# A change to a kernel

A Trainium2 kernel in raw Bass. Each change is traced through the code before it is run; then its result is given, and at the end why.

## The inputs

From the reference program:

~~~python
D_MODEL = 1024
BATCH = 1
SEQ = 256
DEPTH = 1
ATTN_HEADS = 8
ATTN_KV_GROUPS = 2
HEAD_DIM = 64
IDX_HEADS = 4
IDX_DIM = 64
TOPK_MAX = 256
Q_BLOCK = 128
NUM_BUCKETS = 32
MAX_DISTANCE = 128
HGRN_HEADS = 4
HGRN_DIM = 128
HGRN_CHUNK = 64
CONV_W = 512
CONV_K = 3
D_FF = 4 * D_MODEL
ATTN_W = ATTN_HEADS * HEAD_DIM
KV_W = ATTN_KV_GROUPS * HEAD_DIM
HGRN_W = HGRN_HEADS * HGRN_DIM
N_BRANCH = 3
EPS = 1e-6
SPLITS = (ATTN_W, KV_W, KV_W,
          IDX_HEADS * IDX_DIM, IDX_DIM, IDX_HEADS,
          HGRN_W, HGRN_W, HGRN_W, HGRN_W,
          CONV_W, CONV_W, CONV_W,
          N_BRANCH * D_MODEL)
D_IN_PROJ = sum(SPLITS)
DEPTH_2 = 2
CHUNK = 64
QBLOCK = 128
H_FOX = 8
H_CHK = 8
N_LEFT_CHUNKS = 8
BAND = (N_LEFT_CHUNKS + 1) * CHUNK
REL_CLIP = 256
N_REL = CHUNK - 1 + REL_CLIP + 1
FORGET_BIAS = 3.0
H_SB = 8
H_MLA = 8
Q_LORA = 384
KV_LORA = 256
NOPE_DIM = 64
ROPE_DIM = 32
V_DIM = 64
ROPE_THETA = 10000.0
D_FF_2 = 4 * D_MODEL
N_EVEN = (DEPTH_2 + 1) // 2
def setup_inputs(seed=0):
    out = dict(first_inputs(seed))
    for name, value in second_inputs(seed + 1).items():
        if name != "x":
            out[name + "_2"] = value
    return out
def setup_inputs(seed=0):
    import zlib
    import numpy as np
    out = dict(_drawn_inputs(seed))
    spreads = {}
    factors = {'q_norm_g': 8.0,
     'k_norm_g': 8.0,
     'hgrn_norm_g': 8.0,
     'ln_mlp_g': 3.003,
     'norm_mix_2': 2.672,
     'rel_bias_2': 4.986,
     'q_norm_2': 8.0,
     'kv_norm_2': 7.033}
    for name, (base, spread) in spreads.items():
        noise = np.random.default_rng([zlib.crc32(name.encode()), seed]).standard_normal(out[name].shape)
        drawn = base * np.exp(spread * noise) if base else spread * noise
        out[name] = __import__('jax').numpy.asarray(drawn.astype(out[name].dtype))
    for name, factor in factors.items():
        out[name] = (out[name] * factor).astype(out[name].dtype)
    return out
~~~

## The kernel

This version passes the check below. Parts that the changes do not touch are left out, as marked.

~~~python
from contextlib import ExitStack
import concourse.bass as bass
import numpy as np
from concourse import mybir
F32 = mybir.dt.float32
F32R = mybir.dt.float32r
I32 = mybir.dt.int32
ALU = mybir.AluOpType
ACT = mybir.ActivationFunctionType
AX = mybir.AxisListType
P = 128
S = 256
TT = S // P
D = 1024
KT = D // P
UNIT = 1024
RAW = 4
RING = 8
LEAD = 6
EPS = 1e-6
NEG = -1e30
TAKEN = -3e38
FF = 4096
GROUP = 512
PAIRS = (FF // GROUP - 2) // 2
NG = FF // GROUP
HALVES = 2 * NG
HB = 32
# ... lines 29 to 45 left out
    for name, kind, cols in (("aq", "T", 512), ("akv", "T", 260), ("iqk", "F", 384), ("hf", "F", 512),
                             ("hq", "F", 512), ("hi", "T", 512), ("cc", "F", 512), ("ch", "F", 512),
                             ("cb", "F", 512), ("hg", "T", 512)):
# ... lines 49 to 54 left out
    for name, kind, cols in (("fa", "F", 128), ("fq", "F", 512), ("fk", "F", 512), ("fv", "T", 512),
                             ("bv", "T", 512), ("bq", "F", 512), ("bk", "F", 512)):
# ... lines 57 to 61 left out
    for name, kind, cols, nkt in (("sq", "F", 512, KT), ("sk", "F", 512, KT), ("cq", "T", 384, KT),
                                  ("ckv", "T", 288, KT), ("sv", "T", 512, KT), ("uq0", "T", 512, 3),
                                  ("uq1", "T", 256, 3), ("kn", "T", 512, 2), ("vn", "T", 512, 2)):
# ... lines 65 to 77 left out
G_Q, G_K, G_CONV, G_CQ, G_CKV, G_H, G_BF = 48, 49, 50, 62, 65, 67, 68
# ... lines 79 to 81 left out
for _ in range(4):
# ... lines 83 to 89 left out
ARENA = 20744
def model(nc, stream, const, small, pos, relb, rb2, gfin, x_in, scratch, decay, out):
    with ExitStack() as ctx:
# ... lines 93 to 95 left out
        def sem(name):
            if name not in sems:
                sems[name] = ctx.enter_context(nc.semaphore(name))
            return sems[name]
# ... lines 100 to 110 left out
        stat = sb("stat", [P, 256])
        posi = sb("posi", [P, TT], I32)
        arena = sb("arena", [P, ARENA])
        ps = ctx.enter_context(nc.psum_tensor("ps", [P, 8, 512], F32))
        W0, W1, W2, W3 = 4, 5, 6, 7
# ... lines 116 to 125 left out
        def cs(col, n=P):
# ... lines 127 to 169 left out
        gbc = arena[:, 5120:6144]
# ... lines 171 to 198 left out
        qTm = c3(arena[:, 0:2048], a=8)
# ... lines 200 to 205 left out
        junk = qTd.rearrange("p a b -> p (a b)")[:, 0:512]
        kTm = c3(arena[:, 2048:4096], a=8)
        ss = stat[:, 240:244]
        posf = stat[:, 0:2]
        rs = stat[:, 2:4]
        nt = stat[:, 4:6]
        st20 = stat[:, 8:28]
        rs20 = stat[:, 28:48]
        nt20 = stat[:, 48:68]
        mx = stat[:, 68:84]
        nmx = stat[:, 84:100]
        sums = stat[:, 100:116]
        rsum = stat[:, 116:132]
        top8 = stat[:, 132:140]
        wi = stat[:, 140:148].rearrange("p (a b) -> p a b", a=TT)
        g8 = stat[:, 148:149]
        cnq = stat[:, 150:166]
        hdT = stat[:, 200:232]
        bias1 = stat[:, 255:256]
# ... lines 225 to 238 left out
        for n in JOBS:
            pair_of[n] = c % 2
            c += {"M": HALVES, "O": 2}.get(JOBS[n]["kind"], 1)
        la_at = [[(W2 + k // 2, (k % 2) * S) for k in range(3)], [(W2, k * S) for k in range(2)]]
        latent = [[y[:, 1, 0:3, :] for y in Y], [h[:, 0:2, :] for h in hT]]
        G_LAT = (G_CQ, G_CKV)
# ... lines 245 to 262 left out
        steps_ab[29, 0] = [(2, 9)]
        steps_cd = {(24 + n // 2, n % 2): [(3, n)] for n in range(8)}
        steps_cd[24, 0] = [(3, -1), (3, 0)]
        steps_cd[28, 0] = [(3, 8)]
        steps_cd[29, 0] = [(3, 9)]
# ... lines 268 to 273 stand in the diff
            for t in range(TT):
                sp.dma_start(x[:, t, :], x_in[t * P:(t + 1) * P, :]).then_inc(sem(f"x_in{t}"), 16)
            sp.dma_start(cst[:, 0:P], const[:, 0:P]).then_inc(sem("id_in"), 16)
            sp.dma_start(sml[:], small).then_inc(sem("id_in"), 16)
            def load(slot, u):
                sp.dma_start(raw[:, slot, :], stream[u, :, :]).then_inc(sem(f"ld{slot}"), 16)
            def loads(first, last):
                for u in range(first, min(last, -(-first // RAW) * RAW)):
                    sp.wait_ge(sem("lo_done"), u - RAW + 1)
                    load(u % RAW, u)
                first = min(last, -(-first // RAW) * RAW)
                whole = (last - first) // RAW
                if whole:
                    with sp.Fori(0, whole) as r:
                        for slot in range(RAW):
                            sp.wait_ge(sem("lo_done"), r * RAW + (first + slot - RAW + 1))
                            load(slot, r * RAW + (first + slot))
                for u in range(first + whole * RAW, last):
                    sp.wait_ge(sem("lo_done"), u - RAW + 1)
# ... lines 293 to 295 left out
            sp.dma_start(cst[:, P:N_CONST], const[:, P:N_CONST]).then_inc(sem("c_in"), 16)
            sp.dma_start(stat[0:32, 232:240], relb).then_inc(sem("relb_in"), 16)
            sp.dma_start(posi[:], pos).then_inc(sem("p_in"), 16)
# ... lines 299 to 301 left out
            sp.dma_start(Hank2, bass.AP(rb2.tensor, 0, [[1, P], [400, 8], [1, S]])).then_inc(sem("hank"), 16)
            fox = JOBS["fa"]["u0"] // RAW * RAW
            loads(mid_mlp0, fox + 16)
            sp.wait_ge(sem("fx_sum"), 1)
            sp.dma_start(decay, fsum).then_inc(sem("fx_out"), 16)
            loads(fox + 16, fox + 18)
            sp.wait_ge(sem("fx_out"), 16)
            sp.dma_start(bm[:, :, P:3 * P], bass.AP(decay.tensor, 0, [[0, P], [S, 8], [1, S]])).then_inc(sem("fx_all"), 16)
            loads(fox + 18, mid_mlp2)
            sp.dma_start(gbc, bass.AP(gfin.tensor, 0, [[0, P], [1, D]])).then_inc(sem("g_in"), 16)
            loads(mid_mlp2, UNITS)
            for t in range(TT):
# ... lines 314 to 320 stand in the diff
            def three(o, a, b, start, stop):
                pe.matmul(o, a[0], b[0], start=start, stop=False)
                pe.matmul(o, a[0], b[1], start=False, stop=False)
                return pe.matmul(o, a[1], b[0], start=False, stop=stop)
            def wsl(u, a, b):
                return whi[:, u % RING, a:b], wlo[:, u % RING, a:b]
            order = [n for n in JOBS]
            pairs = []
            for n in order:
# ... lines 330 to 336 left out
                elif k == "M":
                    pairs += [((n, h), ("m_sum", HALVES * int(n[3:]) + h + 1)) for h in range(HALVES)]
                else:
                    pairs += [((n, 0), None), ((n, 1), None)]
            idx = {n: i for i, (n, _) in enumerate(pairs)}
# ... lines 342 to 346 left out
            def unit(name, k, X, mid=None):
                j = JOBS[name]
                u = j["u0"] + k
                if k == 0:
                    j["bank"] = pair_free(name)
                pe.wait_ge(sem("lo_done"), u + 1)
                b = j["bank"]
                if j["kind"] == "F":
                    o = ps[:, b + k // 2, (k % 2) * S:(k % 2 + 1) * S]
                    for kt in range(KT):
                        if mid is not None and kt == KT // 2:
                            mid()
                        m = three(o, wsl(u, kt * P, (kt + 1) * P), X(kt), kt == 0, kt == KT - 1)
                else:
                    w = j["cols"]
                    kts = range(k * j["kpu"], min((k + 1) * j["kpu"], j["nkt"]))
                    for t in range(TT):
                        for kt in kts:
                            c = (kt - kts[0]) * w
                            m = three(ps[:, b + t, 0:w], X(kt, t), wsl(u, c, c + w), kt == 0, kt == j["nkt"] - 1)
# ... lines 367 to 371 left out
            def first_two(i, jobs):
                outs = []
                for no, (name, k) in enumerate(jobs):
                    j = JOBS[name]
                    if k == 0:
                        j["bank"] = pair_free(name)
                    outs.append((j["u0"] + k, ps[:, j["bank"] + k // 2, (k % 2) * S:(k % 2 + 1) * S], k == 0))
                for kts in (range(0, KT // 2), range(KT // 2, KT)):
                    for no, (u, o, opens) in enumerate(outs):
                        if kts.start == 0 and no == 1:
                            turn_x(2 * i, 1)
                        pe.wait_ge(sem("lo_done"), u + 1)
                        for kt in kts:
                            if no == 0 and kt % 2 == 0:
                                pe.wait_ge(sem("n_lo"), 8 * i + kt // 2 + 1)
                            a, b = wsl(u, kt * P, (kt + 1) * P), h_all(kt)
                            pe.matmul(o, a[0], b[0], start=opens and kt == 0, stop=kt == KT - 1, skip_group_check=True)
                            pe.matmul(o, a[0], b[1], start=False, stop=kt == KT - 1, skip_group_check=True)
                            m = pe.matmul(o, a[1], b[0], start=False, stop=kt == KT - 1, skip_group_check=True)
# ... lines 391 to 395 left out
            def y_of(slot):
                def f(kt, t):
                    c = slice(t * P, (t + 1) * P)
                    return Y[0][:, slot, kt, c], Y[1][:, slot, kt, c]
                return f
# ... lines 401 to 428 left out
            x_n = arena[:, 0:2048].rearrange("p (a b) -> p a b", a=TT)
# ... lines 430 to 583 left out
            def mlp(i):
                base = JOBS[f"mlp{i}"]["u0"]
                def up_first(u):
                    b = pair_free((f"mlp{i}", 0))
                    for kts in (range(0, KT // 2), range(KT // 2, KT)):
                        for k in range(2):
# ... lines 590 to 597 left out
                            pe.wait_ge(sem("lo_done"), u + k + 1)
# ... lines 599 to 603 left out
                def up(g, u, r=0):
                    if g == 0:
                        up_first(u)
                    for k in range(2 if g == 0 else 0, 4):
# ... lines 608 to 611 left out
                        elif k % 2 == 0:
                            pe.wait_ge(sem("m_sum"), r * 4 + (HALVES * i + half - 1))
# ... lines 614 to 618 left out
                        pe.wait_ge(sem("lo_done"), r * 16 + (u + k + 1))
# ... lines 620 to 623 left out
                def down(g, u, r=0):
                    for k in range(4):
                        if k < 2:
                            pe.wait_ge(sem("m_lo"), r * 4 + (HALVES * i + 2 * g + k + 1))
                        pe.wait_ge(sem("lo_done"), r * 16 + (u + k + 1))
                        half = k // 2
                        for t in range(TT):
                            for q in range(2):
                                kt = 2 * (k % 2) + q
                                m = three(ps[:, W0 + TT * half + t, :], y_of(g % 2)(kt, t),
                                          wsl(u + k, q * 512, (q + 1) * 512),
                                          g == 0 and kt == 0, g == NG - 1 and kt == 3)
                            if g == NG - 1 and k % 2 and t == 0:
                                m.then_inc(sem("acc"), 1)
# ... lines 638 to 643 stand in the diff
                with pe.Fori(0, PAIRS) as r:
# ... lines 645 to 651 stand in the diff
                kh, half, q = k // 4, (k // 2) % 2, k % 2
                if t == 0:
                    if k in (0, 2):
                        j[half] = pair_free((name, half))
                    pe.wait_ge(sem("lo_done"), u + 1)
                for kk in range(2):
                    kt = 2 * q + kk
                    m = three(ps[:, j[half] + t, :], y_of(kh)(kt, t), wsl(u, kk * 512, (kk + 1) * 512),
# ... lines 660 to 664 left out
            def out_job(name, i, a, plan, first):
                for k in range(4):
                    out_part(name, k, 0)
                    steps(plan, first + k, 0)
                    out_part(name, k, 1)
                    steps(plan, first + k, 1)
                pe.wait_ge(sem("y_lo"), Y_DONE[a] + 1)
                for k in (4, 5, 6):
                    out_part(name, k, 0)
                    steps(plan, first + k, 0)
# ... lines 675 to 680 left out
            def spread_rs(i):
                pe.wait_ge(sem("n_rs"), i)
                pe.wait_ge(sem("n_lo"), 8 * i + 4)
                for t in range(TT):
                    m = pe.matmul(ps[:, W3, t * P:(t + 1) * P], rs[:, t:t + 1].to_broadcast([P, P]), cs(C_ID),
# ... lines 686 to 707 left out
            for u, (name, k) in enumerate(seq):
# ... lines 709 to 715 left out
                if u == 5:
                    pe.wait_ge(sem("fx_sum"), 1)
                    for t in range(TT):
                        m = tr(ps[:, W0, 8 * t:8 * t + 8], fsum[:, t * P:(t + 1) * P], 8)
# ... lines 720 to 743 left out
            def sb_sums(p):
                for j in range(2):
                    pe.wait_ge(sem("sb_nl"), 2 * p + j + 1)
                    for n in (sbn_hi, sbn_lo):
                        pe.matmul(ps[:, W0 + j, 0:3 * P], nsuf_r, n[:, j, :], start=False, stop=True,
                                  skip_group_check=True)
                for j in range(2):
                    m = pe.matmul(ps[:, W0 + j, P:S], cs(C_NONE), sbn[:, j, S:S + P], start=False, stop=True,
                                  skip_group_check=True)
# ... lines 753 to 817 left out
        def _(act):
            link_no = [0]
            def link(i):
                link_no[0] += 1
                i.then_inc(sem("act_link"), 1)
                act.wait_ge(sem("act_link"), link_no[0])
# ... lines 824 to 830 left out
            def evac(name, dst, func=ACT.Copy, scale=1.0, wait=None, rows=None):
# ... lines 832 to 843 left out
                if rows is not None:
                    act.wait_ge(sem("n_rs"), rows)
                    act.activation(dst[:, 0, :], src[:, 0, :], func, scale=rs[:, 0:1])
                    act.activation(dst[:, 1, :], src[:, 1, :], func, scale=rs[:, 1:2]).then_inc(sem("evac"), 1)
                    return
                act.activation(dst, src, func, scale=scale).then_inc(sem("evac"), 1)
            def hi_x(i, b):
                act.wait_ge(sem("n_tr"), 4 * i + b + 1)
                for k in (2 * b, 2 * b + 1):
                    m = act.activation(hT[0][:, k, :], ps[:, W0 + b, (k % 2) * S:(k % 2 + 1) * S], ACT.Copy,
                                       scale=sml[:, GAIN[i] + k:GAIN[i] + k + 1])
                m.then_inc(sem("n_hi"), 1)
            def squares(i, half):
                for t in range(TT):
                    c = TT * half + t
                    act.wait_ge(sem("x_ok"), 4 * (i - 1) + c + 1)
                    act.activation(junk, x[:, t, half * 512:(half + 1) * 512], ACT.Square,
                                   accum_out=ss[:, c:c + 1]).then_inc(sem("n_ss"), 1)
                    act.wait_ge(sem("n_ss"), TT + 4 * (i - 1) + c + 1)
# ... lines 863 to 867 left out
            def rsqrt(r, v, ready, count, signal):
                act.wait_ge(sem(ready), count)
                link(act.activation(r, v, ACT.Ln))
                act.activation(r, r, ACT.Exp, scale=-0.5).then_inc(sem(signal), 1)
            def att_step(a, n):
                def exps(n):
# ... lines 874 to 879 left out
                    for j in range(2):
                        m = act.activation(Pb[:, n % 2, j * w:(j + 1) * w], Lb[:, n % 2, j * w:(j + 1) * w], ACT.Exp,
                                           bias=nmx[:, c + j:c + j + 1], accum_out=sums[:, c + j:c + j + 1])
                    m.then_inc(sem("att_exp"), 1)
                def copy(n):
# ... lines 885 to 889 left out
                    act.activation(PTb[:, n % 2, 0:w], ps[:, W2, 0:w], ACT.Copy).then_inc(sem("att_ptc"), 1)
# ... lines 891 to 900 left out
            def y_hi(no, slot):
                for b in range(2):
                    act.wait_ge(sem("y_tr"), 2 * no + b + 1)
                    m = act.activation(Y[0][:, slot, 2 * b:2 * b + 2, :], ps[:, W0 + b, :], ACT.Copy,
                                       scale=sml[:, G_H:G_H + 1])
                    m.then_inc(sem("y_hi"), 1)
            act.preload_act_table_set("natural_log_exp_and_others")
            for t in range(TT):
                act.wait_ge(sem(f"x_in{t}"), 16)
                act.activation(arena[:, 2048 + t * 512:2560 + t * 512], x[:, t, 0:512], ACT.Square,
                               accum_out=ss[:, t:t + 1]).then_inc(sem("n_ss"), 1)
                act.wait_ge(sem("n_ss"), t + 1)
                act.wait_ge(sem("n_v"), t + 1)
                link(act.activation(rs[:, t:t + 1], ss[:, t:t + 1], ACT.Ln, bias=nt[:, t:t + 1], scale=1.0 / D))
                act.activation(rs[:, t:t + 1], rs[:, t:t + 1], ACT.Exp, scale=-0.5).then_inc(sem("n_r"), 1)
# ... lines 916 to 931 left out
            def hi_mixed(b):
                act.wait_ge(sem("mx_tr"), b + 1)
                at = mixed_at(2 * b)
                act.activation(Y8[0][:, at:at + 2, :], ps[:, W0 + b, :], ACT.Copy).then_inc(sem("mx_hi"), 1)
            for u in range(JOBS["wo0"]["u0"]):
# ... lines 937 to 944 left out
                if u in ends:
                    evac(ends[u], *L1[ends[u]])
                    if ends[u][0] == "g":
# ... lines 948 to 950 left out
                        act.activation(g, g, ACT.Exp, scale=-1.0).then_inc(sem("g_ok"), 1)
                if u == 3:
                    act.wait_ge(sem("t5_ps"), 1)
                    act.activation(t5_row, ps[0:8, W0, 0:384], ACT.Copy).then_inc(sem("t5_row"), 1)
# ... lines 955 to 961 left out
                if u == 13:
                    act.wait_ge(sem("qk_tr"), 1)
                    act.activation(kTd, ps[:, W0, 0:S], ACT.Copy, scale=sml[:, G_K:G_K + 1])
                    act.activation(qTd, ps[:, W1:W1 + 2, :].rearrange("p a (b c) -> p (a b) c", b=2), ACT.Copy,
                                   scale=g8).then_inc(sem("qk_T"), 1)
# ... lines 967 to 972 left out
                if u == E_FROM + 1:
                    act.wait_ge(sem("hg_e1"), 1)
                    link(act.activation(hE, hE, ACT.Exp))
                    act.activation(hE, hE, ACT.Ln, bias=bias1).then_inc(sem("hg_ln"), 1)
# ... lines 977 to 983 left out
                if u == E_FROM + 9:
                    act.activation(hE, hE, ACT.Exp, scale=-1.0)
                    act.activation(hX, hX, ACT.Exp, scale=-1.0).then_inc(sem("hg_e2"), 1)
                if H_FROM <= u < H_FROM + 12:
# ... lines 988 to 993 left out
                    if stage == 2:
                        act.wait_ge(sem("hg_o"), hd + 1)
                        act.activation(o_all[:, :, hd * P:(hd + 1) * P],
                                       ps[:, W3, 0:S].rearrange("p (a b) -> p a b", a=TT),
                                       ACT.Copy)
                        for t in range(TT):
                            m = act.activation(up_t[:, t, 0:P], ps[:, W3, t * P:(t + 1) * P], ACT.Square,
                                               accum_out=st20[:, 4 * t + hd:4 * t + hd + 1])
                        m.then_inc(sem("hg_oc"), 1)
                if u == H_FROM + 12:
                    link(act.activation(hE, hgt.rearrange("p a b -> p (a b)"), ACT.Exp, scale=-1.0))
                    link(act.activation(hE, hE, ACT.Ln, bias=bias1))
                    act.activation(hE, hE, ACT.Exp, scale=-1.0).then_inc(sem("hg_sg"), 1)
                    rsqrt(rs20[:, 0:8], nt20[:, 0:8], "hg_v", 1, "hg_r")
# ... lines 1008 to 1020 left out
            def mlp(i):
                base = JOBS[f"mlp{i}"]["u0"]
                def up_crossed(half, u, r=0):
                    b = 2 * ((pair_of[f"mlp{i}"] + half) % 2)
                    act.wait_ge(sem("used"), r * 16 + u)
                    if half >= 2:
                        act.wait_ge(sem("m_sum"), r * 4 + (HALVES * i + half - 1))
                    act.activation(crossed[:, half % 2, :, :], ps[:, b:b + 2, S:2 * S],
                                   ACT.Copy).then_inc(sem("m_cross"), 1)
                def up_hi(half, r=0):
                    g, j = divmod(half, 2)
                    act.wait_ge(sem("m_sq"), r * 4 + (HALVES * i + half + 1))
# ... lines 1033 to 1059 left out
                for g in range(2 + 2 * turns, NG):
                    group(g)
                for k in range(NG * 8 - 4, NG * 8 - 1):
                    hi(base + k + LEAD)
                if i < 2:
                    norm(2 * i + 2, 0)
# ... lines 1066 to 1075 stand in the diff
            base = JOBS["fa"]["u0"]
            def steps(plan, u, part):
                for a, n in plan.get((u, part), ()):
                    att_step(a, n)
            for u in range(29):
# ... lines 1081 to 1092 left out
                if u == 2:
                    act.wait_ge(sem("fx_e"), 1)
                    link(act.activation(fe, fe, ACT.Exp))
                    act.activation(fe, fe, ACT.Ln, bias=bias1[0:8]).then_inc(sem("fx_ln"), 1)
# ... lines 1097 to 1109 left out
            def sb_first(p):
                for j in range(2):
                    act.wait_ge(sem("sb_m"), 2 * p + j + 1)
                    act.activation(sbt[:, j, :], sbt[:, j, :], ACT.Exp).then_inc(sem("sb_e"), 1)
                for j in range(2):
                    act.wait_ge(sem("sb_e"), 2 * p + j + 1)
                    act.activation(sbt[:, j, :], sbt[:, j, :], ACT.Ln, bias=bias1).then_inc(sem("sb_l"), 1)
# ... lines 1117 to 1120 left out
            def sb_second(p):
                act.wait_ge(sem("sb_r"), p + 1)
                act.activation(sba[p], ps[:, W0:W0 + 2, 0:3 * P], ACT.Exp).then_inc(sem("sb_a"), 1)
            def sb_hi(c):
                act.wait_ge(sem("sb_v"), c + 1)
                act.activation(Y[0][:, 0, 2 * c:2 * c + 2, :], c3(ps[:, W2 + c, :], a=2), ACT.Copy).then_inc(sem("sb_hi"), 1)
            def la_squares(c):
                src = (cqt, ckt[:, :, 0:256])[c]
                act.wait_ge(sem("evac"), evac_no[("cq", "ckv")[c]] + 1)
                for t in range(TT):
                    n = src.shape[2]
                    at = 768 * c + t * n
                    m = act.activation(kfl.rearrange("p a b -> p (a b)")[:, at:at + n], src[:, t, :], ACT.Square,
                                       accum_out=st20[:, 2 * c + t:2 * c + t + 1])
                m.then_inc(sem("la_ss"), 1)
            def la_hi(c):
                act.wait_ge(sem("la_tr"), c + 1)
                for kt, (b, col) in enumerate(la_at[c]):
                    m = act.activation(latent[c][0][:, kt, :], ps[:, b, col:col + S], ACT.Copy,
                                       scale=sml[:, G_LAT[c] + kt:G_LAT[c] + kt + 1])
                m.then_inc(sem("la_hi"), 1)
            def ml_copy(c):
                dst, scale = (qTm, 96.0 ** -0.5) if c < 2 else (kTm, 1.0)
                act.wait_ge(sem("ml_tr"), c + 1)
                h, b = 4 * (c % 2), W0 + 2 * (c % 2)
                act.activation(dst[0:96, h:h + 4, :], ps[0:96, b:b + 2, :].rearrange("p a (b c) -> p (a b) c", b=2),
                               ACT.Copy, scale=scale).then_inc(sem("ml_T"), 1)
            for u in range(n3):
# ... lines 1149 to 1162 left out
                if u in (13, 17):
                    c = 0 if u == 13 else 1
                    rsqrt(rs20[:, 2 * c:2 * c + 2], nt20[:, 2 * c:2 * c + 2], "la_v", c + 1, "la_r")
# ... lines 1166 to 1186 left out
            for u in range(n3 + 4, n3 + 7):
                steps(steps_cd, u, 0)
                if u == n3 + 6:
                    o_hi(3, 1)
                hi(base + u + LEAD)
# ... lines 1192 to 1197 stand in the diff
            pool.memset(hA, 0.0)
            pool.memset(hMask, 1.0).then_inc(sem("pl_link"), 1)
            pool.wait_ge(sem("pl_link"), 1)
            pool.memset(c3(hMask, a=NHB)[:, :, 0], 0.0).then_inc(sem("pl_c"), 1)
        @block.vector
        def _(dve):
            link_no = [0]
            def link(i):
                link_no[0] += 1
                i.then_inc(sem("dve_link"), 1)
                dve.wait_ge(sem("dve_link"), link_no[0])
            def lo(u, r=0):
# ... lines 1210 to 1212 left out
                dve.tensor_tensor(wlo[:, u % RING, :], raw[:, u % RAW, :], whi[:, u % RING, :].bitcast(F32),
                                  ALU.subtract).then_inc(sem("lo_done"), 1)
# ... lines 1215 to 1223 left out
            tmp2 = stat[:, 6:8]
            qs = stat[:, 244:246]
            x_n = arena[:, 0:2048].rearrange("p (a b) -> p a b", a=TT)
            def lo_x(i, b):
                dve.wait_ge(sem("n_hi"), 4 * i + b + 1)
                for k in (2 * b, 2 * b + 1):
                    m = dve.scalar_tensor_tensor(hT[1][:, k, :], ps[:, W0 + b, (k % 2) * S:(k % 2 + 1) * S],
                                                 sml[:, GAIN[i] + k:GAIN[i] + k + 1],
                                                 hT[0][:, k, :].bitcast(F32), ALU.mult, ALU.subtract)
                m.then_inc(sem("n_lo"), 1)
            def stats(i):
                dve.wait_ge(sem("n_ss"), TT + 4 * i)
# ... lines 1236 to 1242 stand in the diff
                refine(rs, nt, tmp2, "n_rs")
                dve.wait_ge(sem("n_rs"), i // 2)
            def evac_v(name, dst, scale):
                dve.wait_ge(sem("used"), last_unit(name) + 1)
                b = 2 * pair_of[name]
                dve.scalar_tensor_tensor(dst, ps[:, b:b + 2, :].rearrange("p a (b c) -> p (a b) c", b=2), scale,
# ... lines 1249 to 1255 left out
            def keep_rsB(i):
                dve.wait_ge(sem("rsB_ps"), i)
                link(dve.tensor_copy(rsB, ps[:, W3, 0:S]))
            def att_step(a, n, bias):
# ... lines 1260 to 1268 left out
                for j, h in enumerate(heads(a, n)):
                    m = dve.tensor_tensor_reduce(Lb[:, n % 2, j * w:(j + 1) * w], ps[:, W0 + j, 0:w],
                                                 bias(h, t), 1.0, -3e38, ALU.add, ALU.max, mx[:, c + j:c + j + 1])
                link(m)
                dve.tensor_scalar(nmx[:, c:c + 2], mx[:, c:c + 2], -1.0, None, ALU.mult).then_inc(sem("att_nmx"), 1)
            def att_scale(a, n):
# ... lines 1275 to 1278 left out
                link(dve.reciprocal(rsum[:, c:c + 2], sums[:, c:c + 2]))
# ... lines 1280 to 1283 left out
            def o_lo(a, t):
                dve.wait_ge(sem("o_hi"), 2 * a + t + 1)
                c = slice(t * P, (t + 1) * P)
                dve.tensor_tensor(Y[1][:, Y_SLOT[a], :, c], c3(ps[:, W3, :], a=4),
                                  Y[0][:, Y_SLOT[a], :, c].bitcast(F32), ALU.subtract).then_inc(sem("y_lo"), 1)
            def att_slot(a, n, bias):
                att_step(a, n, bias)
# ... lines 1291 to 1294 left out
            def y_lo(no, slot):
                for b in range(2):
                    dve.wait_ge(sem("y_hi"), 2 * no + b + 1)
                    m = dve.scalar_tensor_tensor(Y[1][:, slot, 2 * b:2 * b + 2, :], c3(ps[:, W0 + b, :], a=2),
# ... lines 1299 to 1301 left out
            def half_squares(t):
                dve.wait_ge(sem(f"x_in{t}"), 16)
                link(dve.tensor_tensor_reduce(arena[:, 3072 + t * 512:3584 + t * 512], x[:, t, 512:D], x[:, t, 512:D],
                                              1.0, 0.0, ALU.mult, ALU.add, ss[:, TT + t:TT + t + 1]))
                dve.tensor_scalar(nt[:, t:t + 1], ss[:, TT + t:TT + t + 1], 1.0 / D, EPS, ALU.mult,
                                  ALU.add).then_inc(sem("n_v"), 1)
            def newton(t):
                r, v, q = rs[:, t:t + 1], tmp2[:, t:t + 1], qs[:, t:t + 1]
                dve.wait_ge(sem("n_ss"), t + 1)
                dve.wait_ge(sem("n_v"), t + 1)
                link(dve.scalar_tensor_tensor(v, ss[:, t:t + 1], 1.0 / D, nt[:, t:t + 1], ALU.mult, ALU.add))
                dve.wait_ge(sem("n_r"), t + 1)
# ... lines 1314 to 1378 left out
            for u in range(JOBS["wo0"]["u0"]):
# ... lines 1380 to 1390 left out
                if u == 7:
# ... lines 1392 to 1398 left out
                    dve.tensor_scalar(nt20, st20, 1.0 / 64, EPS, ALU.mult, ALU.add).then_inc(sem("qk_v"), 1)
# ... lines 1400 to 1455 left out
                if u == E_FROM + 6:
                    end = c32[:, :, HB - 1:HB].to_broadcast([P, 32, HB])
                    dve.tensor_tensor(c3(hX, a=32), end, c32, ALU.subtract).then_inc(sem("hg_c"), 1)
# ... lines 1459 to 1491 left out
                if u == H_FROM + 12:
                    dve.wait_ge(sem("hg_oc"), 4)
                    dve.tensor_scalar(nt20[:, 0:8], st20[:, 0:8], 1.0 / P, EPS, ALU.mult, ALU.add).then_inc(sem("hg_v"), 1)
# ... lines 1495 to 1515 left out
            def residual(r, half, bank, last, rows=False):
                for t in range(TT):
                    if t == 0:
                        dve.wait_ge(sem("acc"), 2 * r + half + 1)
                    else:
                        dve.wait_ge(sem("used"), last + 1)
                    v = x[:, t, half * 512:(half + 1) * 512]
                    if rows:
                        m = dve.scalar_tensor_tensor(v, ps[:, bank + t, :], rs[:, t:t + 1], v, ALU.mult, ALU.add)
                    else:
                        m = dve.tensor_tensor(v, v, ps[:, bank + t, :], ALU.add)
                    m.then_inc(sem("x_ok"), 1)
            for u in range(JOBS["wo0"]["u0"], JOBS["mlp0"]["u0"] - 1):
# ... lines 1529 to 1532 left out
                if u == last_unit("wo0"):
                    residual(0, 0, 2 * pair_of["wo0"], u)
# ... lines 1535 to 1537 left out
            residual(0, 1, 2 * pair_of["wo1"], last_unit("wo1"))
# ... lines 1539 to 1541 left out
            stats(1)
            def mlp(i):
                base = JOBS[f"mlp{i}"]["u0"]
                def up_square(half, r=0):
                    b = 2 * ((pair_of[f"mlp{i}"] + half) % 2)
                    v = summed[:, half % 2, :, :]
                    dve.wait_ge(sem("m_cross"), r * 4 + (HALVES * i + half + 1))
                    dve.tensor_tensor(v, ps[:, b:b + 2, 0:S], crossed[:, half % 2, :, :],
                                      ALU.add).then_inc(sem("m_sum"), 1)
                    dve.wait_ge(sem("m_sum"), r * 4 + (HALVES * i + half + 1))
                    dve.scalar_tensor_tensor(sqr[:, half % 2, :, :], v, 0.0, v, ALU.max,
                                             ALU.mult).then_inc(sem("m_sq"), 1)
                def up_lo(half, r=0):
                    g, j = divmod(half, 2)
                    dve.wait_ge(sem("m_hi"), r * 4 + (HALVES * i + half + 1))
                    dve.tensor_tensor(Y[1][:, g % 2, 2 * j:2 * j + 2, :], sqr[:, half % 2, :, :],
                                      Y[0][:, g % 2, 2 * j:2 * j + 2, :].bitcast(F32),
                                      ALU.subtract).then_inc(sem("m_lo"), 1)
# ... lines 1560 to 1577 left out
                turns = PAIRS if i < 2 else PAIRS - 1
                with dve.Fori(0, turns) as r:
                    group(2, r)
                    group(3, r)
                for g in range(2 + 2 * turns, NG):
# ... lines 1583 to 1599 stand in the diff
            chunked = (cs(C_CK), cst[:, C_Z2:C_Z2 + S])
            bias_of = {1: lambda h, t: bm[:, h, 0:P] if t == 0 else bm[:, h, P:3 * P],
                       2: lambda h, t: bm2[:, h, 0:P] if t == 0 else bm2[:, h, P:3 * P],
                       3: lambda h, t: chunked[t]}
            def steps(plan, u, part):
                for a, n in plan.get((u, part), ()):
                    att_slot(a, n, bias_of[a])
            for u in range(29):
# ... lines 1608 to 1636 left out
                if u == 6:
                    dve.wait_ge(sem("fx_cn"), 1)
                    dve.tensor_copy(cnq, ps[:, W0, 0:16]).then_inc(sem("fx_q"), 1)
# ... lines 1640 to 1657 left out
            def close_out(name, r, between=None):
                p0, u0 = 2 * pair_of[name], JOBS[name]["u0"]
                for k in range(4, 7):
# ... lines 1661 to 1663 left out
                    if k == 5:
                        residual(r, 0, p0, u0 + 5)
# ... lines 1666 to 1668 left out
                residual(r, 1, 2 - p0, u0 + 7)
# ... lines 1670 to 1677 left out
            def sb_first(p):
                dve.wait_ge(sem("sb_z"), p + 1)
                for j in range(2):
                    dve.tensor_scalar(sbt[:, j, :], ps[:, W0 + j, 0:3 * P], 30.0, None, ALU.min).then_inc(sem("sb_m"), 1)
            def sb_second(p):
                for j in range(2):
                    dve.wait_ge(sem("sb_l"), 2 * p + j + 1)
                    dve.tensor_tensor(sbn[:, j, :], sbt[:, j, :], ps[:, W0 + j, 0:3 * P], ALU.max).then_inc(sem("sb_n"), 1)
# ... lines 1686 to 1704 left out
            for u in range(n3):
# ... lines 1706 to 1718 left out
                if u in (12, 16):
                    c = 0 if u == 12 else 1
                    dve.wait_ge(sem("la_ss"), c + 1)
                    dve.tensor_scalar(nt20[:, 2 * c:2 * c + 2], st20[:, 2 * c:2 * c + 2], 1.0 / (384, 256)[c], EPS,
# ... lines 1723 to 1786 left out
                steps(steps_cd, u, 1)
            steps(steps_cd, n3 + 4, 0)
            lo(base + n3 + 3 + LEAD)
            steps(steps_cd, n3 + 5, 0)
            close_out("wob", 4, lambda: o_lo(3, 1))
# ... lines 1792 to 1801 stand in the diff
    def put(col, v):
        c[:, col:col + v.shape[1]] = v
    put(C_ID, np.eye(P))
    put(C_FLIP, np.eye(P)[::-1])
    put(C_TRI, i[:, None] <= i[None, :])
# ... lines 1807 to 1821 left out
def units_of(w, kind, kpu):
    k, cols = w.shape
    w = w.reshape(k // P, P, cols)
    if kind == "F":
        return np.ascontiguousarray(w.reshape(k // P, P, cols // P, P).transpose(2, 1, 0, 3)).reshape(cols // P, P, -1)
    n = -(-(k // P) // kpu)
    out = np.zeros((n, P, UNIT), w.dtype)
    for j in range(n):
        part = w[j * kpu:(j + 1) * kpu].transpose(1, 0, 2)
        out[j, :, :part.shape[1] * cols] = part.reshape(P, -1)
    return out
def layout(a):
# ... lines 1834 to 1837 left out
    mats = {
        "aq": np.ascontiguousarray(w[:, 0:512].reshape(D, 2, 4, 64).transpose(0, 2, 1, 3)).reshape(D, 512),
# ... lines 1840 to 1850 left out
    by_group = a["w_up_attn"][0].reshape(2, 4, 64, D).transpose(1, 0, 2, 3)
    ups = (np.ascontiguousarray(by_group).reshape(512, D), a["w_up_hgrn"][0], a["w_up_conv"][0])
# ... lines 1853 to 1857 left out
    parts = []
    for name, j in JOBS.items():
        if j["kind"] in "TF":
            parts.append(units_of(mats[name], j["kind"], j["kpu"]))
        elif j["kind"] == "O":
            wo = a["w_out_ab_2" if name == "woa" else "w_out_cd_2"][0]
            for kh in range(2):
                for half in range(2):
                    parts.append(units_of(wo[512 * kh:512 * (kh + 1), 512 * half:512 * (half + 1)], "T", 2))
        else:
            up, down = mlps[int(name[3:])]
            ups_ = [units_of(up[:, GROUP * g:GROUP * (g + 1)], "F", KT) for g in range(NG)]
            downs = [np.concatenate([units_of(down[GROUP * g:GROUP * (g + 1), 512 * h:512 * (h + 1)], "T", 2)
# ... lines 1871 to 1909 left out
~~~

## The check

Each version is built for the chip and then run in the instruction-level simulator with its race detector on. The run must end, and the outputs must be finite and agree with the reference within bounds. A version can fail by a data race, a semaphore race, a deadlock, NaN or inf, wrong values, a read of memory that it has not written, or a refusal by the build. The simulator fills memory that was never written with NaN and refuses most reads of bytes that still belong to an earlier tile.

## Change 1, to the kernel above

~~~diff
--- before.py
+++ after.py
@@ -268,6 +268,11 @@
         SB_SCORES = {8: 0, 11: 1, 14: 2, 17: 3}
         SB_SUMS = {u + 2: p for u, p in SB_SCORES.items()}
         MIX_LAST = last_unit(f"u{BRANCHES[2]}1")
+        END_PARTS = [(0, slice(0, 512)), (0, slice(512, D)), (1, slice(0, 512)), (1, slice(512, 768)), (1, slice(768, D))]
+        END_AT = (0, 2, 5)
+        end_ss = stat[:, 8:13]
+        rs_end = stat[:, 244:246]
+        y_end = arena[:, 0:2048].rearrange("p (a b) -> p a b", a=TT)
         GAIN = (G_MIX, G_MLP, G_N2, G_M2, G_N2 + 8, G_M2 + 8)
         @block.sync
         def _(sp):
@@ -314,7 +319,7 @@
                 for half in range(2):
                     sp.wait_ge(sem("y_out"), 2 * t + half + 1)
                     c = slice(half * 512, (half + 1) * 512)
-                    sp.dma_start(out[t * P:(t + 1) * P, c], x[:, t, c]).then_inc(sem("stored"), 16)
+                    sp.dma_start(out[t * P:(t + 1) * P, c], y_end[:, t, c]).then_inc(sem("stored"), 16)
             sp.wait_ge(sem("stored"), 16 * 2 * TT)
         @block.tensor
         def _(pe):
@@ -638,6 +643,28 @@
                         m.then_inc(sem("used"), 1)
                         if g == NG - 1 and k == 2 and i < 2:
                             turn_x(2 * i + 2, 0)
+                def down_last(u):
+                    for t in range(TT):
+                        for half in range(2):
+                            for k in (2 * half, 2 * half + 1):
+                                if t == 0:
+                                    if half == 0:
+                                        pe.wait_ge(sem("m_lo"), HALVES * i + 2 * NG - 1 + k)
+                                    pe.wait_ge(sem("lo_done"), u + k + 1)
+                            whole, left, right = slice(0, 512), slice(0, S), slice(S, 512)
+                            pieces = [(ps[:, W0 + TT * half + t, :], whole, False)]
+                            if half == 1 and t == 1:
+                                pieces = [(ps[:, W3, left], left, False), (ps[:, 0, left], right, True)]
+                            for o, c, fresh in pieces:
+                                for kt in range(4):
+                                    k = 2 * half + kt // 2
+                                    col = (kt % 2) * 512
+                                    y = y_of((NG - 1) % 2)(kt, t)
+                                    w = wsl(u + k, col + c.start, col + c.stop)
+                                    pe.matmul(o, y[0], w[0], start=fresh and kt == 0, stop=False)
+                                    pe.matmul(o, y[0], w[1], start=False, stop=False)
+                                    m = pe.matmul(o, y[1], w[0], start=False, stop=kt == 3)
+                                m.then_inc(sem("end_acc"), 1)
                 up(0, base)
                 up(1, base + 4)
                 down(0, base + 8)
@@ -645,7 +672,10 @@
                     for q in range(2):
                         up(2 + q, base + 12 + 8 * q, r)
                         down(1 + q, base + 16 + 8 * q, r)
-                down(NG - 1, base + 8 * NG - 4)
+                if i < 2:
+                    down(NG - 1, base + 8 * NG - 4)
+                else:
+                    down_last(base + 8 * NG - 4)
             def out_part(name, k, t):
                 j = JOBS[name]
                 u = j["u0"] + k
@@ -1066,10 +1096,6 @@
                 if i < 2:
                     norm(2 * i + 2, 1, base + NG * 8 - 1 + LEAD)
                     rsqrt(rs, nt, "n_v", i + 3, "n_r")
-                else:
-                    squares(6, 0)
-                    squares(6, 1)
-                    rsqrt(rs, nt, "n_v", 5, "n_r")
             mlp(0)
             L2 = {"fa": fa.unsqueeze(1), "fv": fv, "bv": bv}
             ends = {last_unit(n): n for n in L2}
@@ -1192,6 +1218,18 @@
             norm(5, 0)
             norm(5, 1, base + n3 + 7 + LEAD)
             mlp(2)
+            for t in range(TT):
+                first, last = END_AT[t], END_AT[t + 1] - 1
+                for i in range(first, last + 1):
+                    _, c = END_PARTS[i]
+                    act.wait_ge(sem("end_x"), i + 1)
+                    act.activation(junk[:, 0:c.stop - c.start], x[:, t, c], ACT.Square,
+                                   accum_out=end_ss[:, i:i + 1]).then_inc(sem("end_sq"), 1)
+                    act.wait_ge(sem("end_sq"), i + 1)
+                act.wait_ge(sem("end_v"), t + 1)
+                r = rs[:, t:t + 1]
+                link(act.activation(r, end_ss[:, last:last + 1], ACT.Ln, bias=nt[:, t:t + 1], scale=1.0 / D))
+                act.activation(r, r, ACT.Exp, scale=-0.5).then_inc(sem("end_r"), 1)
         @block.gpsimd
         def _(pool):
             pool.memset(warm, 1.0).then_inc(sem("pl_w"), 1)
@@ -1236,7 +1274,7 @@
                 link(dve.tensor_tensor(nt, ss[:, 0:2], ss[:, 2:4], ALU.add))
                 if i % 2:
                     link(dve.tensor_scalar(nt, nt, 1.0 / D, EPS, ALU.mult, ALU.add))
-                    link(dve.reciprocal(rs, nt))
+                    link(dve.reciprocal(rs_end if i == 5 else rs, nt))
                     return
                 dve.tensor_scalar(nt, nt, 1.0 / D, EPS, ALU.mult, ALU.add).then_inc(sem("n_v"), 1)
                 dve.wait_ge(sem("n_r"), i // 2 + 2)
@@ -1583,17 +1621,16 @@
                     group(g)
                 for k in range(NG * 8 - 4, NG * 8 - 1):
                     lo(base + k + LEAD)
-                    if k == NG * 8 - 3:
+                    if i < 2 and k == NG * 8 - 3:
                         residual(2 * i + 1, 0, W0, base + k, True)
                 if i < 2:
                     lo_x(2 * i + 2, 0)
                     lo_x(2 * i + 2, 1)
-                residual(2 * i + 1, 1, W2, base + NG * 8 - 1, True)
-                if i < 2:
+                    residual(2 * i + 1, 1, W2, base + NG * 8 - 1, True)
                     lo_x(2 * i + 2, 2)
                     lo_x(2 * i + 2, 3)
                     lo(base + NG * 8 - 1 + LEAD)
-                stats(2 * i + 2)
+                    stats(2 * i + 2)
             mlp(0)
             base = JOBS["fa"]["u0"]
             causal = (cs(C_CM), cst[:, C_Z:C_Z + S])
@@ -1792,10 +1829,36 @@
             mlp(2)
             dve.wait_ge(sem("g_in"), 16)
             for t in range(TT):
+                first, last = END_AT[t], END_AT[t + 1] - 1
+                for i in range(first, last + 1):
+                    _, c = END_PARTS[i]
+                    bank = 0 if i == 4 else W0 + TT * (c.start // 512) + t
+                    dve.wait_ge(sem("end_acc"), i + 1)
+                    cols = slice(c.start, D) if i == 3 else c
+                    v = x[:, t, cols]
+                    dve.scalar_tensor_tensor(v, ps[:, bank, 0:cols.stop - cols.start], rs_end[:, t:t + 1], v, ALU.mult,
+                                             ALU.add).then_inc(sem("end_x"), 1)
+                    if i == last:
+                        dve.wait_ge(sem("end_sq"), last)
+                        v = nt[:, t:t + 1]
+                        if last - first == 2:
+                            link(dve.tensor_tensor(end_ss[:, first:first + 1], end_ss[:, first:first + 1],
+                                                   end_ss[:, first + 1:first + 2], ALU.add))
+                        dve.tensor_scalar(v, end_ss[:, first:first + 1], 1.0 / D, EPS, ALU.mult,
+                                          ALU.add).then_inc(sem("end_v"), 1)
+                    dve.wait_ge(sem("end_x"), i + 1)
+                    m = dve.tensor_tensor(x_n[:, t, c], x[:, t, c], gbc[:, c], ALU.mult)
+                link(m)
+                r, v, q = rs[:, t:t + 1], nt[:, t:t + 1], tmp2[:, t:t + 1]
+                dve.wait_ge(sem("end_sq"), last + 1)
+                dve.wait_ge(sem("end_v"), t + 1)
+                link(dve.scalar_tensor_tensor(q, end_ss[:, last:last + 1], 1.0 / D, v, ALU.mult, ALU.add))
+                dve.wait_ge(sem("end_r"), t + 1)
+                link(dve.scalar_tensor_tensor(q, r, q, r, ALU.mult, ALU.mult))
+                link(dve.tensor_scalar(q, q, -0.5, 1.5, ALU.mult, ALU.add))
                 for half in range(2):
                     c = slice(half * 512, (half + 1) * 512)
-                    dve.scalar_tensor_tensor(x[:, t, c], x[:, t, c], rs[:, t:t + 1], gbc[:, c], ALU.mult,
-                                             ALU.mult).then_inc(sem("y_out"), 1)
+                    dve.tensor_scalar(x_n[:, t, c], x_n[:, t, c], r, q, ALU.mult, ALU.mult).then_inc(sem("y_out"), 1)
 def constants():
     i = np.arange(P)
     c = np.zeros((P, N_CONST), np.float32)
~~~

### Trace

1. Hunks in order.
 - Setup: `END_PARTS`, `END_AT`; new views `end_ss` = stat 8:13, `rs_end` = stat 244:246, `y_end` = arena 0:2048.
 - SP: the store source changes from `x` to `y_end`.
 - PE: `down_last` writes banks 4, 6, 5, 7 and bank 0, and increments `end_acc`, not `used` or `acc`. It is called for i = 2 only.
 - ACT: `squares(6, ...)` and the last `rsqrt` go. A tail loop uses `junk`, `end_ss`, `rs`, `nt`, `end_x`, `end_sq`, `end_v`, `end_r`.
 - DVE: `stats(5)` writes `rs_end`. The residuals and `stats(6)` go for i = 2. A new tail writes `x`, `x_n`, `nt`, `tmp2`.

2. PE units. Is `down_last` the same sum? The old code uses unit k with `kt = 2 * (k % 2) + q` and weights `q * 512`. The new code uses `k = 2 * half + kt // 2` and `col = (kt % 2) * 512`: for half 1, kt 3 it takes unit 3, column 512, and `y_of(1)(3, t)`. That agrees. The three products per kt are y0·w0, y0·w1, y1·w0, as in `three`. The call starts at base+60, giving units 60..63.

3. PE waits. Old `m_lo` for g = 7 is 16i+14+k+1 = 16i+15+k; new is `HALVES*i + 2*NG - 1 + k` = 16i+15+k, for k = 0 and 1. Both are met at t = 0, half 0. `lo_done` is awaited for all four units during t = 0, before t = 1 reuses them.

4. The split piece. For t = 1, half 1, bank 7 columns 0:256 get the last group's sum. Columns 256:512 of bank 7 keep groups 0..6 only, and the last group's right part goes fresh to bank 0, columns 0:256. Is anything lost? DVE at i = 3 uses `cols = slice(c.start, D)` = 512:1024, so it adds all 512 columns of bank 7 to x. At i = 4, bank 0 adds `ps[:, 0, 0:256]` to 768:1024. The sum is complete, each part scaled by `rs_end[:, 1:2]`.

5. Bank 0 reuse. It belonged to the up halves. Could a reader of it still be active? `m_lo` at 16i+16 follows `m_hi`, `m_sq`, `m_sum` and `m_cross` of half 15. ACT's crossing copy precedes DVE's sum through `m_cross`. PE waits for this before its first matmul of `down_last`. Bank 0 is opened with `start=fresh and kt == 0`; the Trainium skill says such a matmul clears the bits of its bank and overwrites, so nothing stale is added, and no other group is open there.

6. Open accumulation in bank 7. Columns 256:512 get no `stop=True`. The skill's PSUM page says the last flag has no observable effect and that a synchronised read of a partial sum is allowed. The left matmuls use `start=False`, so no bits of the bank are cleared. How the group check treats a stop covering part of an opened region is not shown; `skip_group_check` appears elsewhere and is not given here. This stays a small residual doubt.

7. Bank collisions. `end_acc` counts 1..5 come after banks 4, 6, 5, 7, 0. DVE reads bank 4 while PE may write 6, then 6 against 5, 5 against 7, 7 against 0. PE never returns to a bank already released. PE completes matmuls in program order, so each count covers its earlier matmuls. No overlap is found.

8. Missing `used` and `acc`. Who waited for them? `residual(5, ...)` is skipped for i = 2. `up_crossed` waits for units up to group 7's up, below base+60. Loading slots waits on use eight units back, at most base+55 for the last unit; the body of `hi` is left out, but calls past the stream's end were already made for i = 2. SP's loads wait on `lo_done`. No stranded wait is seen.

9. `rs_end`. Columns 244:246 are also DVE's `qs`, used by `newton` at the start of the same queue. `link(dve.reciprocal(rs_end ...))` waits for completion, so the tail reads finished bytes. `rs` now keeps the layer's earlier values in the last MLP; its printed readers there were the residuals, which now take `rs_end`. The reciprocal, not the square root, is the old scaling too.

10. DVE and ACT at t = 0.
 - i = 0: DVE waits `end_acc` 1, adds bank 4, `end_x` becomes 1, DVE waits for it, then writes `x_n`. ACT squares into `end_ss[0]`, giving `end_sq` 1.
 - i = 1: bank 4 + 2·1 + 0 = 6; `end_x` 2. As i is last, DVE waits `end_sq` 1, writes nt = ss0/D + EPS, `end_v` 1.
 - ACT squares the second half, `end_sq` 2, waits `end_v` 1, takes Ln of ss1/D + nt, then Exp, `end_r` 1.
 - DVE waits `end_sq` 2 and `end_r` 1. No cycle: DVE's `end_v` needs only square 0.

11. t = 1. i = 2: bank 5. i = 3: bank 7, `end_x` 4; ACT squares only 512:768. DVE at i = 4 writes 768:1024 of x. Can that race with ACT's square 3? The ranges are disjoint. Its read of bytes written at i = 3 follows the wait `end_x` 4. Then DVE waits `end_sq` 4, adds `end_ss[3]` into `end_ss[2]` and links. ACT meanwhile writes column 4 only. ACT's Ln waits `end_v` 2. The parts 512 + 256 + 256 cover the row once.

12. Arithmetic. q = v, then r·v·r, then 1.5 − 0.5·q: one Newton step. The result x·g·r·q equals the normalised row. Every step is linked. `link(m)` waits for the last `x_n` product; the earlier products precede it in the strict FIFO that the skill gives for VectorE, so the in-place scaling follows them.

13. Borrowed memory. `end_ss` shares columns with `st20`, last used for the latent norms, long before. `junk` was already written by `squares(6, 0)` while the last down ran on PE, and each write is followed by a wait on `end_sq`. Does `x_n` in arena 0:2048 overlap something PE still reads? At this time PE reads Y and weights. `qTm` occupies the same 0:2048 during the steps that overlap `out_part`, which reads Y slots, so overlap with Y would have broken that code. The crossing, sum and square buffers are finished once `m_lo` reaches its end. The addresses themselves are left out.

14. Operands and stores. Each DVE instruction takes at most one PSUM tensor; the scalars are fp32 [P, 1]. The widest `junk` slice is 512. `gbc` is guarded by `g_in` 16 before the loop. SP waits `y_out` 2t+half+1, which follows the scaling of exactly those columns.

15. Weighing. No fault is found in counts, values or order. The riskiest new access is DVE's read of all of bank 7 at i = 3 while PE produces the right part. It closes because `pieces` sends that part to `ps[:, 0, left]`, and i = 4 adds it after `end_acc` 5. The doubts left are the group check of step 6 and the unseen addresses of step 13. The forecast is a pass.

Verdict before the run: it passes the check (chance of passing: 84 in 100).

### Result

The version passed the check.

## Why change 1 passed

A near version failed with a data race:

~~~text
PsumBankConflict: PSUM bank conflict (core 0): DVE READ(ps) and the earlier PE WRITE(ps) both use PSUM bank 7, partitions 0-31, and nothing orders them: the earlier instruction is PE instruction #5659 and engine DVE is only synchronized with PE instructions through #5653.
Prior Instruction I-5429 :  PE Matmult out=[dt.float32@ps_set+3840:[[4096, 128], [1, 256]]] in=[dt.float32r@whi_set+2816:[[8192, 128], [1, 256]], dt.float32r@y_lo_set+1920:[[2048, 128], [1, 128]]] start_tensor_calc=False stop_tensor_calc=True tile_size=(128, 128) tile_position=(0, 0)  update:S[end_acc]++1
[cut]
~~~

From that version to this one:

~~~diff
--- before.py
+++ after.py
@@ -652,18 +652,18 @@
                                         pe.wait_ge(sem("m_lo"), HALVES * i + 2 * NG - 1 + k)
                                     pe.wait_ge(sem("lo_done"), u + k + 1)
-                            whole = slice(0, 512)
-                            parts = (whole,) if half == 0 or t == 0 else (slice(0, S), slice(S, 512))
-                            for k, cols in ((2 * half, (whole,)), (2 * half + 1, parts)):
-                                for c in cols:
-                                    for q in range(2):
-                                        kt = 2 * (k % 2) + q
-                                        y = y_of((NG - 1) % 2)(kt, t)
-                                        w = wsl(u + k, q * 512 + c.start, q * 512 + c.stop)
-                                        for a, b in ((0, 0), (0, 1), (1, 0)):
-                                            end = len(cols) == 2 or ((a, q) == (1, 1) and (k % 2 == 1 or len(parts) == 2))
-                                            m = pe.matmul(ps[:, W0 + TT * half + t, c], y[a], w[b], start=False,
-                                                          stop=end, skip_group_check=len(cols) == 2)
-                                    if k % 2:
-                                        m.then_inc(sem("end_acc"), 1)
+                            whole, left, right = slice(0, 512), slice(0, S), slice(S, 512)
+                            pieces = [(ps[:, W0 + TT * half + t, :], whole, False)]
+                            if half == 1 and t == 1:
+                                pieces = [(ps[:, W3, left], left, False), (ps[:, 0, left], right, True)]
+                            for o, c, fresh in pieces:
+                                for kt in range(4):
+                                    k = 2 * half + kt // 2
+                                    col = (kt % 2) * 512
+                                    y = y_of((NG - 1) % 2)(kt, t)
+                                    w = wsl(u + k, col + c.start, col + c.stop)
+                                    pe.matmul(o, y[0], w[0], start=fresh and kt == 0, stop=False)
+                                    pe.matmul(o, y[0], w[1], start=False, stop=False)
+                                    m = pe.matmul(o, y[1], w[0], start=False, stop=kt == 3)
+                                m.then_inc(sem("end_acc"), 1)
                 up(0, base)
                 up(1, base + 4)
@@ -1833,8 +1833,10 @@
                 for i in range(first, last + 1):
                     _, c = END_PARTS[i]
-                    bank = W0 + TT * (c.start // 512) + t
+                    bank = 0 if i == 4 else W0 + TT * (c.start // 512) + t
                     dve.wait_ge(sem("end_acc"), i + 1)
-                    dve.scalar_tensor_tensor(x[:, t, c], ps[:, bank, c.start % 512:c.start % 512 + c.stop - c.start],
-                                             rs_end[:, t:t + 1], x[:, t, c], ALU.mult, ALU.add).then_inc(sem("end_x"), 1)
+                    cols = slice(c.start, D) if i == 3 else c
+                    v = x[:, t, cols]
+                    dve.scalar_tensor_tensor(v, ps[:, bank, 0:cols.stop - cols.start], rs_end[:, t:t + 1], v, ALU.mult,
+                                             ALU.add).then_inc(sem("end_x"), 1)
                     if i == last:
                         dve.wait_ge(sem("end_sq"), last)
~~~

The easiest place to break is row tile t = 1, second half. DVE is meant to start on the left columns while PE still works on the right ones.

In the near version both parts stayed in one bank, `ps[:, W0 + TT * half + t, c]`, with 4 + 2 + 1 = 7. After `end_acc` 4, DVE read bank 7 while PE wrote its right part. The message names that write: offset 3840 = 7·512 + 256, 256 columns wide, `update:S[end_acc]++1`. DVE was synchronized through PE #5653 and the conflicting write is #5659, six matmuls later, which is the right part's two `q` times three products for the last unit. The columns are disjoint, but the PSUM page's rule is by bank × quadrant, not by address.

This version sends the right part to `(ps[:, 0, left], right, True)`. The last write to bank 7 then carries `end_acc` 4, and DVE awaits that before `cols = slice(c.start, D) if i == 3 else c` reads the whole bank. Groups 0 to 6 of the right columns are added there. The last group's share comes from bank 0 after `end_acc` 5. Bank 0 is free by then: the `m_lo` wait follows the last crossing copy and sum, and `start=fresh and kt == 0` discards its old contents.

The trace in hindsight. The forecast was right. Steps 4 and 7 decided it: the split sends the last products to bank 0, so DVE never reads a bank that PE is still writing. Step 5 closed the reuse of bank 0.



Step 6 left open whether the group check accepts a stop over only part of bank 7; the pass settles that. Step 8 rests on the left-out body of `hi`. Step 13 rests on left-out addresses of Y and `junk`, inferred from other uses. The run shows no race or wrong values from either.

To carry over. When a matmul output is split so that a reader can start early, check that the part still being written lies in another PSUM bank (or another quadrant) than the part being read; disjoint columns of one bank still collide.
